# Gated recurrence and retention block followed by a product-key expert layer

A Trainium2 kernel in Tile, and a series of changes to it. Each change is traced through the code, then its result is given.

The front builds normalised channel-major activations as high and low parts, runs eight 128-channel recurrence blocks beside four retention heads, merges them and writes the token-major residual to `x1d`. TensorE does most large products through `mm3`, three matmuls per pair of split operands. ScalarE and VectorE make the splits and gates, and Tile derives all waits from the tiles' accesses. The expert layer writes dense weights for the first 384 tokens to `wd` and computes activation rows in `s_stage`; rows below `SPILL` go to DRAM and the others stay in `RING` slots. A closing loop over 128 rows multiplies each row by its weights and accumulates into `outs` in PSUM, while the generator `gen` handles the last 128 tokens and `finish` normalises and stores each group.

## The inputs

The reference program's inputs, by name, type and shape:

~~~text
x: float32 [1, 512, 1024]
c: float32 [1, 1024]
ctx: float32 [1, 256, 1024]
c_ctx: float32 [1024]
mod_w: float32 [1, 1024, 6144]
mod_b: float32 [1, 6144]
norm1_g: float32 [1, 1024]
norm2_g: float32 [1, 1024]
w_in: float32 [1, 1024, 7168]
ret_decay: float32 [1, 2, 4]
conv_w: float32 [1, 4, 1024]
conv_b: float32 [1, 1024]
lru_wa: float32 [1, 2, 8, 128, 128]
lru_ba: float32 [1, 2, 1024]
lru_wx: float32 [1, 2, 8, 128, 128]
lru_bx: float32 [1, 2, 1024]
lru_lambda: float32 [1, 2, 1024]
w_ret_out: float32 [1, 1024, 1024]
w_lru_out: float32 [1, 1024, 1024]
w_out: float32 [1, 1024, 1024]
peer_wq: float32 [1, 1024, 1024]
peer_keys: float32 [1, 8, 2, 128, 64]
peer_u: float32 [1, 16384, 1024]
peer_v: float32 [1, 16384, 1024]
final_g: float32 [1024]
~~~

## The kernel

This version passes the check below. Parts that the changes do not touch are left out, as marked.

~~~python
import math
from contextlib import ExitStack
import numpy as np
import concourse.bass as bass
import concourse.tile as tile
from concourse import mybir
from concourse._compat import with_exitstack
from concourse.masks import make_identity
F32 = mybir.dt.float32
F32R = mybir.dt.float32r
F16 = mybir.dt.float16
I32 = mybir.dt.int32
U32 = mybir.dt.uint32
AF = mybir.ActivationFunctionType
OP = mybir.AluOpType
AX = mybir.AxisListType
PSUM = bass.MemoryType.PSUM
D = 1024
KT = 8
NX = 512
NC_ = 256
NT = NX + NC_
EPS = 1e-6
H = 8
TOPK = 16
ROWLEN = [16, 8, 5, 4, 3, 2, 2, 2] + [1] * 8
STARTS = [sum(ROWLEN[:a]) for a in range(16)]
NCAND = sum(ROWLEN)
COLS = {}
# ... lines 30 to 34 left out
NCOLS = _n
DT = 384
SPILL, RING = 57, 9
GFIRST, GSTEPS, SSTEPS = 10, 252, 116
HELD = 4
AHEAD = 2
NROW = 4
TORD = (0, 1, 3, 2)
HG = 4
WG = 16
NG_ = DT // WG
WI = 8
@with_exitstack
def block_kernel(ctx: ExitStack, tc: tile.TileContext, A):
    nc = tc.nc
    V, S, PE, G, SY = nc.vector, nc.scalar, nc.tensor, nc.gpsimd, nc.sync
    def f(ap):
        return ap.bitcast(F32)
    def split(hi, lo, src):
        S.activation(hi, src, AF.Copy)
        V.tensor_tensor(lo, src, f(hi), op=OP.subtract)
    def mm3(out, wh, wl, xh, xl, start, stop):
        PE.matmul(out, wh, xh, start=start, stop=False)
        PE.matmul(out, wh, xl, start=False, stop=False)
        PE.matmul(out, wl, xh, start=False, stop=stop)
    const = ctx.enter_context(tc.tile_pool(name="const", bufs=1, reuse_waits="tile"))
    hp = ctx.enter_context(tc.tile_pool(name="hp", bufs=1, reuse_waits="tile"))
    dram = ctx.enter_context(tc.tile_pool(name="dram", bufs=1, space=bass.MemoryType.DRAM))
    front = ExitStack()
    wst = ctx.enter_context(tc.tile_pool(name="wst", bufs=2, reuse_waits="tile"))
    wsp = ctx.enter_context(tc.tile_pool(name="wsp", bufs=4, reuse_waits="tile"))
    psa = ExitStack()
    psA = psa.enter_context(tc.tile_pool(name="psA", bufs=3, space=PSUM, reuse_waits="tile"))
    def psum(cols=512, name="ps"):
        if cols > 512:
            return psA.tile([128, 1024], F32, name=name, tag="ps2")
        return psA.tile([128, 512], F32, name=name, tag="ps1", bufs=2)
    def load_split(src, st, sp):
        n, m = src.shape[1:]
        w = st.tile([128, n, m], F32, name="w", tag="w")
        SY.dma_start(w, src)
        wh = sp.tile([128, n, m], F32R, name="wh", tag="wh")
        wl = sp.tile([128, n, m], F32R, name="wl", tag="wl")
        split(wh, wl, w)
        return wh, wl
# ... lines 80 to 91 left out
    def prefetch(n):
        while plan and len(ahead) < n:
            ahead.append(load_split(plan.pop(0), wst, wsp))
    def wtile():
        prefetch(1)
        w = ahead.pop(0)
        prefetch(AHEAD)
        return w
    cols = const.tile([128, NCOLS], F32, name="cols")
    SY.dma_start(cols, A["cols"])
    def col(name, i=0, n=1):
        o, w = COLS[name]
        return cols[:, o + i:o + i + n]
    ident = const.tile([128, 128], F32, name="ident")
    make_identity(nc, ident)
    onesf = const.tile([128, 128], F32, name="onesf")
    V.memset(onesf, 1.0)
    mean256 = const.tile([128, 128], F32, name="mean256")
    S.activation(mean256, onesf, AF.Copy, scale=1.0 / 256)
    scol = const.tile([128, KT, 2], F32, name="scol")
# ... lines 112 to 115 left out
    mod1 = const.tile([128, KT, 2, 2], F32, name="mod1")
    modb1 = const.tile([128, KT, 2], F32, name="modb1")
    V.tensor_copy(modb1, col("mod_b", 0, 16).rearrange("p (q k) -> p k q", q=2))
    mod2 = const.tile([128, 32], F32, name="mod2")
    scal1 = const.tile([128, KT, 2], F32, name="scal1")
    hh = hp.tile([128, KT, NX], F32R, name="hh", tag="hh")
    hl = hp.tile([128, KT, NX], F32R, name="hl", tag="hl")
    mid = front.enter_context(tc.tile_pool(name="mid", bufs=1, reuse_waits="tile"))
    hcp = ExitStack()
    hc_ = hcp.enter_context(tc.tile_pool(name="hc", bufs=1, reuse_waits="tile"))
    ch = hc_.tile([128, KT, NC_], F32R, name="ch")
    cl = hc_.tile([128, KT, NC_], F32R, name="cl")
    sstk = ExitStack()
    st = sstk.enter_context(tc.tile_pool(name="start", bufs=1, reuse_waits="tile"))
    c2 = st.tile([2, D], F32, name="c2")
    SY.dma_start(c2, A["c2"])
    t2 = st.tile([2, D], F32, name="t2", tag="mscr")
# ... lines 133 to 135 left out
    sel = st.tile([2, 2, 128], F32, name="sel")
    V.tensor_copy(sel, ident[:2, :2].unsqueeze(2).to_broadcast([2, 2, 128]))
    m1 = mid.tile([128, 2, 2 * D], F32, name="m1")
# ... lines 139 to 144 left out
    xT = mid.tile([128, KT, NX], F32, name="xT", tag="m0")
    for k in range(0, KT, 4):
        SY.dma_start(xT[:, k:k + 4], A["xT"][:, k:k + 4])
    rstd = st.tile([128, NT], F32, name="rstd")
    def inv_rms(src, o, n):
        ps = psum(n if n == NX else D, name="ps_ss")
        ssq = st.tile([128, NX], F32, name="ssq")
        S.activation(ssq[:, :n], src[:, 0], AF.Square)
        for k in range(1, KT):
            sq = st.tile([128, NX], F32, name="sq", bufs=2)
# ... lines 155 to 161 left out
    def mod_load(k):
        if k < NROW:
            mw = st.tile([128, KT, 256], F32, name="mw", bufs=2)
            SY.dma_start(mw, A["mod_a"][k])
        else:
            mw = st.tile([128, 2, D], F32, name="mwc", bufs=4)
            SY.dma_start(mw, A["mod_c"][k - NROW])
        return mw
    def mod_rows1(k, mw, pr):
        for q in range(KT):
            PE.matmul(pr[:2, :256], scol[:, q], mw[:, q], start=q == 0, stop=q == KT - 1)
        row = st.tile([2, 256], F32, name="row", bufs=2)
        S.activation(row, pr[:2, :256], AF.Copy)
        for p in range(2):
            t = PE.transpose(pr[:, 256 + 2 * p:258 + 2 * p], row[:, 128 * p:128 * p + 128], ident[:2, :2])
        m = mod1[:, k]
        V.tensor_tensor(m, pr[:, 256:260].rearrange("p (q s) -> p q s", q=2), modb1[:, k].unsqueeze(2).to_broadcast([128, 2, 2]), op=OP.add)
        V.scalar_tensor_tensor(scal1[:, k], m[:, 1], 1.0, col("n1g", k).to_broadcast([128, 2]), op0=OP.add, op1=OP.mult)
        return t
    def mod_dots(k, mw, s):
        m = mod1[:, k]
        for p in range(2):
            scr = st.tile([128, D], F32, name="mscr")
            V.scalar_tensor_tensor(scr, mw[:, p], 1.0, crow[:, s], op0=OP.mult, op1=OP.mult, accum_out=m[:, p, s:s + 1])
        V.tensor_tensor(m[:, :, s], m[:, :, s], modb1[:, k], op=OP.add)
        V.scalar_tensor_tensor(scal1[:, k, s:s + 1], m[:, 1, s:s + 1], 1.0, col("n1g", k), op0=OP.add, op1=OP.mult)
    def normed(src, n, s, k, h_, l_):
        xn = st.tile([128, NX], F32, name="xn", bufs=2)
        shift = mod1[:, k, 0, s:s + 1]
        V.scalar_tensor_tensor(xn[:, :n], src[:, k], scal1[:, k, s:s + 1], rstd[:, s * NX:s * NX + n], op0=OP.mult, op1=OP.mult)
        S.activation(h_[:, k], xn[:, :n], AF.Identity, bias=shift)
        V.scalar_tensor_tensor(l_[:, k], xn[:, :n], shift, f(h_[:, k]), op0=OP.add, op1=OP.subtract)
    inv_rms(xT, 0, NX)
    KORD = (0, 4, 1, 2, 5, 6, 3, 7)
# ... lines 196 to 212 left out
    spin = const.tile([128, 24], F32, name="spin")
    V.tensor_copy(spin[:, 0:16], col("lam", 0, 16))
    SY.dma_start(spin[:, 16:24], A["rd"].to_broadcast([128, 8]))
    sp = const.tile([128, 24], F32, name="sp")
    sp_w = const.tile([128, 24], F32, name="sp_w")
    sp_z = const.tile([128, 24], F32, name="sp_z")
    sp_q = const.tile([128, 24], F32, name="sp_q")
# ... lines 220 to 232 left out
    sp4 = const.tile([128, 16], F32, name="sp4")
    V.tensor_scalar(sp4, sp[:, 0:16], 4.0, None, op0=OP.mult)
    nsp4 = const.tile([128, 16], F32, name="nsp4")
    V.tensor_scalar(nsp4, sp[:, 0:16], -4.0, None, op0=OP.mult)
    hb = const.tile([128, 32], F32, name="hb")
    V.tensor_scalar(hb, col("ba", 0, 32), 0.5, None, op0=OP.mult)
    epsc = const.tile([128, 1], F32, name="epsc")
    V.memset(epsc, EPS)
    lgam = const.tile([128, 8], F32, name="lgam")
    V.tensor_scalar(lgam, sp[:, 16:24], -1.0, None, op0=OP.mult)
    nlgam = sp[:, 16:24]
    lg768 = const.tile([128, 4], F32, name="lg768")
# ... lines 245 to 252 left out
    eg = front.enter_context(tc.tile_pool(name="eg", bufs=1, reuse_waits="tile", side="right"))
    lru = mid.tile([128, KT, NX], F32, name="lru", tag="m0")
    ret = mid.tile([128, KT, NX], F32, name="ret", tag="m1")
    def proj_ctx(out, wh, wl):
        for k in range(KT):
            mm3(out[:, NX:NT], wh[:, k], wl[:, k], ch[:, k], cl[:, k], k == 0, k == KT - 1)
    def proj(out, wh, wl, xh=None, xl=None, ctx_too=False):
        xh, xl = (hh, hl) if xh is None else (xh, xl)
        for k in range(KT):
            mm3(out[:, :NX], wh[:, k], wl[:, k], xh[:, k], xl[:, k], k == 0, k == KT - 1)
        if ctx_too:
            proj_ctx(out, wh, wl)
    def lru_in(c, pu, pp):
        u = lp.tile([128, NT], F32, name="u")
# ... lines 267 to 274 left out
        uh = lp.tile([128, NT], F32R, name="uh")
        ul = lp.tile([128, NT], F32R, name="ul")
        split(uh, ul, u)
        x5 = lp.tile([128, NX], F32, name="x5", tag="q")
        S.activation(x5, pp, AF.Copy)
        g5 = lp.tile([128, NX], F32, name="g5")
# ... lines 281 to 286 left out
    def lru_scan(c, u, uh, ul, g5):
        gwh, gwl = wtile()
        roots = lp.tile([128, 2, NT], F32, name="roots")
        decays, ins = [], []
        for d in range(2):
            gates = []
            for q in range(2):
# ... lines 294 to 296 left out
                gt = roots[:, d] if q == 0 else lp.tile([128, NT], F32, name="gi", bufs=2)
# ... lines 298 to 301 left out
            a = lp.tile([128, NT], F32, name="a", bufs=2)
            q = lp.tile([128, NT], F32, name="q")
# ... lines 304 to 322 left out
    def rope_split(hi, lo, p, scale=1.0):
        x = rp.tile([128, NX], F32, name="rx", tag="P", bufs=2)
        t = rp.tile([128, NX], F32, name="rt", bufs=1)
        S.activation(x, p[:, :NX], AF.Copy, scale=scale)
        for a in (0, 64):
            b = 64 - a
            V.tensor_tensor(t[a:a + 64], x[b:b + 64], ssin[b:b + 64], op=OP.mult)
        V.tensor_tensor(x, x, cos, op=OP.mult)
        V.tensor_tensor(x, x, t, op=OP.add)
        split(hi, lo, x)
    def head(h):
        sx = rp.tile([128, 896], F32, name="sx")
        sc = rp.tile([128, 640], F32, name="sc")
        def distance(n, base):
            t = rp.tile([128, n], F32, name="dist", tag="rt", bufs=1)
            G.iota(t, pattern=[[1, n]], base=base, channel_multiplier=-1, allow_small_or_imprecise_dtypes=True)
            return t
# ... lines 340 to 342 left out
        t1 = rp.tile([128, 128], F32, name="dt1", tag="P", bufs=2)
        t2 = rp.tile([128, 128], F32, name="dt2", tag="P", bufs=2)
# ... lines 345 to 350 left out
        for i in (0, 320):
            t1 = rp.tile([128, 320], F32, name="dt1", tag="P", bufs=2)
# ... lines 353 to 357 left out
        kh = rp.tile([128, NT], F32R, name="kh")
        kl = rp.tile([128, NT], F32R, name="kl")
        rope_split(kh[:, :NX], kl[:, :NX], pk)
        split(kh[:, NX:], kl[:, NX:], pk[:, NX:NT])
        qh = rp.tile([128, NX], F32R, name="qh")
        ql = rp.tile([128, NX], F32R, name="ql")
        rope_split(qh, ql, pq, 128.0 ** -0.5)
        yield
        vh = rp.tile([128, 6, 256], F32R, name="vh")
        vl = rp.tile([128, 6, 256], F32R, name="vl")
        wv = [wtile() for i in range(2)]
        for t2 in range(3):
# ... lines 370 to 376 left out
            vm = rp.tile([128, 2], F32, name="vm", bufs=2)
# ... lines 378 to 385 left out
        for j in range(6):
            pS = psum(name="pS")
            mm3(pS, kh[:, 128 * j:128 * j + 128], kl[:, 128 * j:128 * j + 128], qh, ql, True, True)
            P = rp.tile([128, NX], F32, name="P", bufs=2)
# ... lines 390 to 394 left out
            Ph = rp.tile([128, NX], F32R, name="Ph", bufs=2)
            Pl = rp.tile([128, NX], F32R, name="Pl", bufs=2)
# ... lines 397 to 402 left out
        for m in range(2):
            sq = rp.tile([128, NX], F32, name="osq", tag="P", bufs=2)
# ... lines 405 to 408 left out
        def gated(m):
            pp = psum(name="p3")
            proj(pp, *wtile())
            g3 = rp.tile([128, NX], F32, name="g3", tag="P", bufs=2)
            S.activation(g3, pp, AF.Tanh, scale=0.5)
            V.scalar_tensor_tensor(g3, g3, 1.0, pp, op0=OP.add, op1=OP.mult)
            return g3
# ... lines 416 to 418 left out
        mean = rp.tile([128, NX], F32, name="mean", tag="rt", bufs=1)
# ... lines 420 to 422 left out
        for m, tag in enumerate(("qh", "ql")):
            d.append(rp.tile([128, NX], F32, name=f"d{m}", tag=tag))
# ... lines 425 to 430 left out
    def gate_tanh(c, g, pool=None):
        pg = psum(D if pool is None else NX, name="pgm")
        proj(pg, *wtile())
        gates[c, g] = (pool or eg).tile([128, NX], F32, name=f"t{g}", tag=f"t{g + 1}" if pool else f"t{c}{g}")
        S.activation(gates[c, g], pg[:, :NX], AF.Tanh, scale=0.5)
    with ExitStack() as es:
        lps = ExitStack()
        lp = lps.enter_context(tc.tile_pool(name="lp", bufs=1, reuse_waits="tile", side="right"))
        rp = es.enter_context(tc.tile_pool(name="rp", bufs=1, reuse_waits="tile"))
        cos = rp.tile([128, NX], F32, name="cos")
        ssin = rp.tile([128, NX], F32, name="ssin")
        SY.dma_start(cos, A["cos"])
        SY.dma_start(ssin, A["ssin"])
        for h in range(4):
            hd = head(h)
            next(hd)
            if h == 0:
# ... lines 448 to 450 left out
                proj_ctx(pk, *first[2])
            else:
                pu, pp, pk, pq = psum(NT, name="pu"), psum(name="p5"), psum(NT, name="pk"), psum(name="pq")
                proj(pu, *wtile(), ctx_too=True)
                proj(pp, *wtile())
                li = lru_in(2 * h, pu, pp)
                proj(pk, *wtile(), ctx_too=True)
                proj(pq, *wtile())
            hd.send((pk, pq))
            lru_scan(2 * h, *li)
            next(hd)
            pu, pp = psum(NT, name="pu"), psum(name="p5")
            proj(pu, *wtile(), ctx_too=True)
            proj(pp, *wtile())
            li = lru_in(2 * h + 1, pu, pp)
            next(hd)
            lru_scan(2 * h + 1, *li)
            if h == 3:
                lps.close()
                lm = front.enter_context(tc.tile_pool(name="lm", bufs=1, reuse_waits="tile", side="right"))
                lruh = lm.tile([128, KT, NX], F32R, name="lruh")
                lrul = lm.tile([128, KT, NX], F32R, name="lrul")
                for c in range(KT):
                    split(lruh[:, c], lrul[:, c], lru[:, c])
            next(hd)
            if h == 3:
                for c, g in early:
                    gate_tanh(c, g)
            next(hd, None)
    hcp.close()
    g1c, sh2, sc2, g2c = (mod2[:, 8 * i:8 * i + 8] for i in range(4))
    scal2 = const.tile([128, KT], F32, name="scal2")
    x1d = dram.tile([128, 4, D], F32, name="x1d")
    with ExitStack() as es:
        mg = es.enter_context(tc.tile_pool(name="mg", bufs=2, reuse_waits="tile"))
        modb = mg.tile([128, 4, D], F32, name="modb", tag="x1", bufs=1)
        scrow = modb[:, 0]
        SY.dma_start(scrow, A["c_row"].to_broadcast([128, D]))
        def silu_row():
            t = modb[:, 1]
            S.activation(t, scrow, AF.Tanh, scale=0.5)
            V.tensor_scalar(t, t, 1.0, 0.5, op0=OP.add, op1=OP.mult)
            V.tensor_tensor(scrow, scrow, t, op=OP.mult)
        def mod_rows(j0):
            for j in range(j0, j0 + 4):
                mw = modb[:, 1 + j % 3]
                SY.dma_start(mw, A["mod_t"][j])
                V.scalar_tensor_tensor(mw, mw, 1.0, scrow, op0=OP.mult, op1=OP.mult, accum_out=mod2[:, j:j + 1])
        silu_row()
        reth = mg.tile([128, KT, NX], F32R, name="reth", bufs=1)
        retl = mg.tile([128, KT, NX], F32R, name="retl", bufs=1)
        for c in range(KT):
            split(reth[:, c], retl[:, c], ret[:, c])
        yh = mid.tile([128, KT, NX], F32R, name="yh", tag="m0")
        yl = mid.tile([128, KT, NX], F32R, name="yl", tag="m1")
        for c in range(KT):
            for g, (sh_, sl_) in ((1, (lruh, lrul)), (0, (reth, retl))):
                if (c, g) not in early:
                    gate_tanh(c, g, mg)
                t = gates[c, g]
                pm = psum(name="pmm")
# ... lines 512 to 514 left out
            V.tensor_tensor(t1, t1, t2, op=OP.add)
            V.tensor_scalar(t1, t1, 0.5, None, op0=OP.mult)
            split(yh[:, c], yl[:, c], t1)
            if c < 4:
                mod_rows(8 * c)
# ... lines 520 to 522 left out
        psa.close()
        psS = ctx.enter_context(tc.tile_pool(name="psS", bufs=2, space=PSUM, reuse_waits="tile"))
        psw = ExitStack()
        psW = psw.enter_context(tc.tile_pool(name="psW", bufs=1, space=PSUM, reuse_waits="tile"))
        def ps_of(name, pool):
            if pool is psS:
                return psS.tile([128, 512], F32, name=name, tag="pS")
            return psW.tile([128, 512], F32, name=name, tag="pps", bufs=2)
        wo = []
        for q, (pool, th, tl) in enumerate(((lm, "lruh", "lrul"), (mg, "reth", "retl"))):
            wo.append([pool.tile([128, 4, KT, 128], F32R, name=f"wo{t}", tag=t, bufs=1) for t in (th, tl)])
            for c in range(4):
                w = wst.tile([128, KT, 128], F32, name="w", tag="w")
                SY.dma_start(w, A["w_out"][4 * q + c])
                split(wo[q][0][:, c], wo[q][1][:, c], w)
        x1 = mg.tile([128, KT, NX], F32, name="x1", tag="x1", bufs=1)
        h2h = hp.tile([128, KT, NX], F32R, name="h2h", tag="hh")
        h2l = hp.tile([128, KT, NX], F32R, name="h2l", tag="hl")
        HN = NX // 2
        for hf in range(2):
            if hf:
                wqs = [load_split(A["wq"][i], wst, wsp) for i in range(HG)]
            tk = slice(HN * hf, HN * hf + HN)
            ps = ps_of("ps_ss2", psW)
            for c in range(KT):
                pm = ps_of("pout", psS)
                wh, wl = (t[:, c % 4] for t in wo[c // 4])
                for k in range(KT):
                    mm3(pm[:, :HN], wh[:, k], wl[:, k], yh[:, k, tk], yl[:, k, tk], k == 0, k == KT - 1)
                xc = mg.tile([128, HN], F32, name="xc")
                SY.dma_start(xc, A["xT"][:, c, tk])
                V.scalar_tensor_tensor(x1[:, c, tk], pm[:, :HN], g1c[:, c:c + 1], xc, op0=OP.mult, op1=OP.add)
                sq = mg.tile([128, HN], F32, name="sq2", tag="t1") if c else mg.tile([128, HN], F32, name="ssq", bufs=1)
                S.activation(sq, x1[:, c, tk], AF.Square)
                if c == 0:
                    ssq = sq
                else:
                    V.tensor_tensor(ssq, ssq, sq, op=OP.add)
            PE.matmul(ps[:, :HN], onesf, ssq, start=True, stop=True)
            rstd = mg.tile([128, HN], F32, name="rstd2", bufs=1)
            V.tensor_scalar(rstd, ps[:, :HN], 1.0 / D, EPS, op0=OP.mult, op1=OP.add)
            S.activation(rstd, rstd, AF.Sqrt)
            V.reciprocal(rstd, rstd)
            for c in range(KT):
                t1 = mg.tile([128, HN], F32, name="t1")
                V.scalar_tensor_tensor(t1, x1[:, c, tk], scal2[:, c:c + 1], rstd, op0=OP.mult, op1=OP.mult)
                S.activation(h2h[:, c, tk], t1, AF.Identity, bias=sh2[:, c:c + 1])
                V.scalar_tensor_tensor(h2l[:, c, tk], t1, sh2[:, c:c + 1], f(h2h[:, c, tk]), op0=OP.add, op1=OP.subtract)
            for c in range(KT):
                pt = ps_of("ptok", psW)
                for q in range(2):
                    PE.transpose(pt[:, 128 * q:128 * q + 128], x1[:, c, HN * hf + 128 * q:HN * hf + 128 * q + 128], ident)
                xt = mg.tile([128, 2, 128], F32, name="xt", tag="xt")
                S.activation(xt, pt[:, :HN].rearrange("p (t n) -> p t n", t=2), AF.Copy)
                SY.dma_start(x1d[:, 2 * hf:2 * hf + 2, 128 * c:128 * c + 128], xt)
    front.close()
    LOW = -3.0e38
    ndt = DT // 128
    pb = ctx.enter_context(tc.tile_pool(name="pb", bufs=1, reuse_waits="tile"))
    wd = dram.tile([128, NG_, 128, WG], F32, name="wd")
    def top16(vals, idx, src, scr):
        V.max(vals[:, 0:8], src)
        V.max_index(idx[:, 0:8], vals[:, 0:8], src)
        V.match_replace(scr, vals[:, 0:8], src, LOW)
        V.max(vals[:, 8:16], scr)
        V.max_index(idx[:, 8:16], vals[:, 8:16], scr)
    def top_keys(pool, lists, s, h):
        vals, idx = lists
        for p in range(2):
            scr = pool.tile([128, 128], F32, name="tscr", bufs=2)
            top16(vals[:, h, p], idx[:, h, p], s[:, p], scr)
    def top_pairs(pool, lists, **big):
        vals, idx = lists
        cand = pool.tile([128, H, NCAND], F32, name="cand")
        for a in range(8):
            V.tensor_tensor(cand[:, :, STARTS[a]:STARTS[a] + ROWLEN[a]], vals[:, :, 1, :ROWLEN[a]],
                            vals[:, :, 0, a:a + 1].to_broadcast([128, H, ROWLEN[a]]), op=OP.add)
        V.tensor_tensor(cand[:, :, 42:50], vals[:, :, 0, 8:16], vals[:, :, 1, 0:1].to_broadcast([128, H, 8]), op=OP.add)
        top = pool.tile([128, H, 16], F32, name="top")
        ci = pool.tile([128, H, 16], U32, name="ci")
        for h in range(H):
            scr = pool.tile([128, NCAND], F32, name="cscr", bufs=2)
            top16(top[:, h], ci[:, h], cand[:, h], scr)
        g = pool.tile([128, H, 16], F32, name="g", bufs=2)
        V.tensor_tensor(g, top, top[:, :, 0:1].to_broadcast([128, H, 16]), op=OP.subtract)
        S.activation(g, g, AF.Exp)
        gs = pool.tile([128, H], F32, name="gs")
        V.tensor_reduce(gs, g, axis=AX.X, op=OP.add)
        V.reciprocal(gs, gs)
        gk = pool.tile([128, 16, H], F32, name="gk", bufs=2)
        V.tensor_tensor(gk.rearrange("p k h -> p h k"), g, gs.unsqueeze(2).to_broadcast([128, H, 16]), op=OP.mult)
        lst = pool.tile([128, 2, 16, H], F16, name="lst")
        V.tensor_copy(lst.rearrange("p q m h -> p h q m"), idx)
        dif = pool.tile([128, 2, 16, H], F16, name="dif")
        V.tensor_copy(dif[:, :, 0], lst[:, :, 0])
        V.tensor_tensor(dif[:, :, 1:], lst[:, :, 1:], lst[:, :, :15], op=OP.subtract)
        cf = pool.tile([128, 16, H], F16, name="cf")
        V.tensor_copy(cf.rearrange("p k h -> p h k"), ci)
        e1 = pool.tile([128, 16, H], F32, name="e1", bufs=2)
        e2 = pool.tile([128, 16, H], F32, name="e2", bufs=2)
        def total(out, prod, w):
            n = w // 2
            while n > 1:
                V.tensor_tensor(prod[:, :n], prod[:, :n], prod[:, n:2 * n], op=OP.add)
                n //= 2
            V.tensor_tensor(out, prod[:, 0], prod[:, 1], op=OP.add)
        for k0, w in ((0, 8), (8, 16)):
            def at(x, n):
                return x[:, :n].unsqueeze(2).to_broadcast([128, n, 8, H])
            def work(name, n, bufs=1):
                return pool.tile([128, 16, 8, H], F16, name=name, **(big or dict(bufs=bufs)))[:, :n]
            ck = cf[:, k0:k0 + 8]
            mask, prod = work("mask", w), work("prod", w, 2)
            V.tensor_tensor(mask, ck.unsqueeze(1).to_broadcast([128, w, 8, H]), at(starts, w), op=OP.is_ge)
            V.tensor_tensor(prod, mask, at(dif[:, 0], w), op=OP.mult)
            total(e1[:, k0:k0 + 8], prod, w)
            prod = work("prod", 8, 2)
            V.tensor_tensor(prod, mask[:, :8], at(nlens, 8), op=OP.mult)
            b = pool.tile([128, 8, H], F16, name="b", bufs=2)
# ... lines 642 to 645 left out
            mask, prod = work("mask", w), work("prod", w, 2)
            V.tensor_tensor(mask, b.unsqueeze(1).to_broadcast([128, w, 8, H]), at(ranks, w), op=OP.is_ge)
            V.tensor_tensor(prod, mask, at(dif[:, 1], w), op=OP.mult)
            total(e2[:, k0:k0 + 8], prod, w)
        return gk, e1, e2
    ranks = pb.tile([128, 16, H], F16, name="ranks")
    starts = pb.tile([128, 16, H], F16, name="starts")
    nlens = pb.tile([128, 16, H], F16, name="nlens")
    for m in range(16):
        G.memset(ranks[:, m], float(m))
        G.memset(starts[:, m], float(STARTS[m]))
        G.memset(nlens[:, m], -float(ROWLEN[m - 1]) if m else 0.0)
    def key_lists(pool, t):
        return pool.tile([128, H, 2, 16], F32, name=f"vals{t}"), pool.tile([128, H, 2, 16], U32, name=f"idx{t}")
    sd = dram.tile([128, H, 2, 128], F32, name="sd")
    acc = pb.tile([128, D], F32, name="acc")
    fgr = pb.tile([128, D], F32, name="fgr")
    SY.dma_start(fgr, A["fg"].to_broadcast([128, D]))
    g2r = pb.tile([128, D], F32, name="g2r")
    for n in range(2):
        pg = psS.tile([128, 512], F32, name="pg2", tag="pS")
        for c in range(4):
            dg = pb.tile([128, 128], F32, name="dg")
            V.tensor_scalar(dg, ident, g2c[:, 4 * n + c:4 * n + c + 1], None, op0=OP.mult)
            PE.matmul(pg[:, 128 * c:128 * c + 128], onesf, dg, start=True, stop=True)
        S.activation(g2r[:, 512 * n:512 * n + 512], pg, AF.Copy)
    gd = dram.tile([128, SPILL, DT], F32, name="gd")
    Gs = {}
    def s_stage(j):
        ps = psS.tile([128, 512], F32, name="pS")
        uh, ul = load_split(A["uT"][j], wst, wsp)
        for k in range(KT):
            mm3(ps[:, :DT], uh[:, k], ul[:, k], h2h[:, k, :DT], h2l[:, k, :DT], k == 0, k == KT - 1)
        gt = pb.tile([128, DT], F32, name="gt", bufs=RING)
        S.activation(gt, ps[:, :DT], AF.Gelu_apprx_tanh)
        if j < SPILL:
            SY.dma_start(gd[:, j], gt)
        else:
            Gs[j] = gt
    s_next = 0
    def s_more(n=1):
        nonlocal s_next
        for _ in range(n):
            if s_next < 128:
                s_stage(s_next)
                s_next += 1
    gpx = ExitStack()
    gp = gpx.enter_context(tc.tile_pool(name="gp", bufs=1, reuse_waits="tile"))
    act = gp.tile([128, 128], F32, name="act")
    gg = gp.tile([128, 128], F32, name="gg")
    ei = gp.tile([128, 128], I32, name="ei")
    h2t = gp.tile([128, D], F32, name="h2t")
    def gather_prep(pool):
        lists = key_lists(pool, ndt)
        for h in range(H):
            s = pool.tile([128, 2, 128], F32, name="sc", bufs=4)
            SY.dma_start(s, sd[:, h])
            top_keys(pool, lists, s, h)
        g, e1, e2 = top_pairs(pool, lists)
        ef = pool.tile([128, H, 16], F32, name="ef")
        V.scalar_tensor_tensor(ef, e1, 128.0, e2, op0=OP.mult, op1=OP.add)
        V.tensor_copy(ei, ef.rearrange("p a b -> p (a b)"))
        S.activation(gg, g.rearrange("p a b -> p (a b)"), AF.Copy)
        for n in range(2):
            pt = psW.tile([128, 512], F32, name="pt", tag="pq", bufs=4)
# ... lines 711 to 715 left out
    def gather_rows():
        for j in range(128):
            row = gp.tile([128, D], F32, name="row", bufs=4)
# ... lines 719 to 724 left out
        for j in range(128):
            row = gp.tile([128, D], F32, name="row", bufs=4)
# ... lines 727 to 733 left out
    with ExitStack() as es:
        p1 = es.enter_context(tc.tile_pool(name="p1", bufs=1, reuse_waits="tile"))
        lists = [key_lists(p1, t) for t in range(ndt)]
        kw = p1.tile([128, H, 256], F32, name="kw", tag="stg", bufs=2)
        SY.dma_start(kw, A["keys"].rearrange("h p k -> p h k"))
        HN = NX // 2
        for h0 in range(0, H, HG):
            ws = [load_split(A["wq"][h0 + i], wst, wsp) for i in range(HG)] if h0 else wqs
            s_more(1)
            pqs = [psW.tile([128, 512], F32, name="ppq", tag="pq", bufs=4) for _ in range(HG)]
            for hf in range(2):
# ... lines 745 to 748 left out
                for i, pq in enumerate(pqs):
                    h = h0 + i
                    q = p1.tile([128, HN], F32, name="pqf", tag="ohB", bufs=2)
                    S.activation(q, pq[:, HN * hf:HN * hf + HN], AF.Copy)
                    pS = psW.tile([128, 512], F32, name="pps", bufs=2)
                    for tt in range(2):
                        t = 2 * hf + tt
                        PE.matmul(pS[:, 256 * tt:256 * tt + 256], q[:, 128 * tt:128 * tt + 128], kw[:, h], start=True, stop=True)
                        s = p1.tile([128, 2, 128], F32, name="sc", bufs=4)
# ... lines 758 to 762 left out
        iof = p1.tile([128, 128], F32, name="iof")
        G.iota(iof, pattern=[[1, 128]], base=0, channel_multiplier=0, allow_small_or_imprecise_dtypes=True)
        iota = p1.tile([128, 128, 2], F16, name="iota")
        V.tensor_copy(iota, iof.unsqueeze(2).to_broadcast([128, 128, 2]))
        iota8 = iota.unsqueeze(1).to_broadcast([128, 8, 128, 2])
        SC = 2.0 ** 14
        slots = gslot = done = 0
        gen = None
        for t in TORD:
# ... lines 772 to 777 left out
            for src in (e1, e2, g):
                pt = psW.tile([128, 512], F32, name="pt", tag="pq", bufs=4)
                PE.transpose(pt[:, :128], src.rearrange("p a b -> p (a b)"), ident)
                tr.append(pt)
            e1T = p1.tile([128, 128], F16, name="e1T")
            e2T = p1.tile([128, 128], F16, name="e2T")
            ghT = p1.tile([128, 128], F16, name="ghT")
            glT = p1.tile([128, 128], F16, name="glT")
# ... lines 786 to 789 left out
            for tg in range(128 // WG):
                stg = p1.tile([128, 128, WG], F32, name="stg", bufs=2)
                for t0 in range(0, WG, 16):
                    o = tg * WG + t0
                    B = p1.tile([128, 8, 128, 2], F16, name="ohB", bufs=2)
                    Ah = p1.tile([128, 8, 128, 2], F16, name="ohAh", bufs=2)
                    Al = p1.tile([128, 8, 128, 2], F16, name="ohAl", bufs=2)
                    def tok(x):
                        return x[:, o:o + 16].rearrange("p (g i) -> p g i", i=2).unsqueeze(2).to_broadcast([128, 8, 128, 2])
# ... lines 799 to 802 left out
                    for q in range(4):
                        pw = psW.tile([128, 4, 128], F32, name="pw", tag="pq", bufs=4)
                        for i in range(4):
# ... lines 806 to 808 left out
                            PE.matmul(pw[:, i], B[:, xg, :, xi], Al[:, xg, :, xi], start=False, stop=True)
                        S.activation(stg[:, :, t0 + 4 * q:t0 + 4 * q + 4], pw.rearrange("p t i -> p i t"), AF.Copy, scale=1.0 / SC)
                    slots += 1
                    s_more((SPILL + RING - 1) * slots // NG_ - s_next)
                SY.dma_start(wd[:, t * (128 // WG) + tg], stg)
                if gen:
                    gslot += 1
                    with tc.issue_after(paced.ins):
                        while done < GFIRST * gslot // (8 * (ndt - TORD.index(ndt))):
                            done += 1
                            next(gen)
    psw.close()
    psO = ctx.enter_context(tc.tile_pool(name="psO", bufs=1, space=PSUM, reuse_waits="tile"))
    ph = gpx.enter_context(tc.tile_pool(name="ph", bufs=1, reuse_waits="tile"))
    outs = [psO.tile([128, D], F32, name=f"po{t}") for t in range(ndt)]
    def finish(t, src, xt):
        xo = gp.tile([128, D], F32, name="xo", tag="row", bufs=4)
        ss = gp.tile([128, 2], F32, name="ss", bufs=4)
        hs = [slice(512 * n, 512 * n + 512) for n in range(2)]
        for n, o in enumerate(hs):
            V.tensor_tensor(xo[:, o], src[:, o], g2r[:, o], op=OP.mult)
            V.tensor_tensor(xo[:, o], xo[:, o], xt[:, o], op=OP.add)
            S.activation(xt[:, o], xo[:, o], AF.Square, accum_out=ss[:, n:n + 1])
        V.tensor_tensor(ss[:, 0:1], ss[:, 0:1], ss[:, 1:2], op=OP.add)
        S.activation(ss[:, 0:1], ss[:, 0:1], AF.Sqrt, scale=1.0 / D, bias=epsc)
        V.reciprocal(ss[:, 0:1], ss[:, 0:1])
        for o in hs:
            V.scalar_tensor_tensor(xo[:, o], xo[:, o], ss[:, 0:1], fgr[:, o], op0=OP.mult, op1=OP.mult)
            SY.dma_start(A["out"][0, 128 * t:128 * t + 128, o], xo[:, o])
    def load_x1(t):
        if t in (1, 2):
            xt = ph.tile([128, D], F32, name="xt", tag="vw", bufs=2)
        else:
            xt = gp.tile([128, D], F32, name="xt", tag="row", bufs=4)
        SY.dma_start(xt, x1d[:, t])
        return xt
    wts = {}
    NR = 128 - SPILL
    order, q = [], 0
    for i in range(NR):
        order.append(SPILL + i)
        while q < SPILL * (i + 1) // NR:
            order.append(q)
            q += 1
    s_first = s_next
    last = []
    for n_, j in enumerate(order):
        ring = j >= SPILL
        while s_next < min(128, s_first + (128 - s_first) * (n_ + 1) // SSTEPS) or (ring and s_next <= j):
            s_more()
        if ring:
            a = Gs.pop(j)
        else:
            a = ph.tile([128, DT], F32, name="gr", bufs=2)
            SY.dma_start(a, gd[:, j])
        if j // WI not in wts:
            wt = ph.tile([128, NG_, WI, WG], F32, name="wt" if ring else "wu", bufs=2 if ring else 1)
            SY.dma_start(wt, wd[:, :, j // WI * WI:j // WI * WI + WI, :])
            wts[j // WI] = wt
        wt = wts[j // WI]
        ah, al = (ph.tile([128, DT], F32R, name=f"a{m}", bufs=HELD) for m in "hl")
        if n_ < 128 - HELD:
            v = ph.tile([128, D], F32, name="vw", bufs=2)
            SY.dma_start(v, A["v"][128 * j:128 * j + 128])
            vh, vl = (ph.tile([128, D], F32R, name=f"vw{m}", bufs=2) for m in "hl")
            split(vh, vl, v)
        else:
            vh, vl = (t.rearrange("p n m -> p (n m)") for t in
                      load_split(A["v"][128 * j:128 * j + 128].rearrange("p (n m) -> p n m", m=128), wst, wsp))
        af = ph.tile([128, DT], F32, name="af")
        paced = V.tensor_tensor(af.rearrange("p (g t) -> p g t", t=WG), a.rearrange("p (g t) -> p g t", t=WG), wt[:, :, j % WI], op=OP.mult)
        split(ah, al, af)
        last.append((ah, al, vh, vl))
        if n_ == 127 - HELD:
            with tc.issue_after(paced.ins):
                S.activation(gp.tile([128, 1], F32, name="ws"), epsc, AF.Sqrt)
        if n_ < 128 - HELD or n_ == 127:
            for t in range(ndt):
                for n in range(2):
                    for i, (ah, al, vh, vl) in enumerate(last):
                        mm3(outs[t][:, 512 * n:512 * n + 512], ah[:, 128 * t:128 * t + 128], al[:, 128 * t:128 * t + 128],
                            vh[:, 512 * n:512 * n + 512], vl[:, 512 * n:512 * n + 512], n_ == 0, n_ == 127 and i == HELD - 1)
                if n_ == 127:
                    finish(t, outs[t], load_x1(t))
            last = []
        with tc.issue_after(paced.ins):
            while gen and done < GFIRST + GSTEPS * (n_ + 1) // 128:
                done += 1
                if next(gen, 1):
                    gen = None
                    finish(ndt, acc, load_x1(ndt))
    gpx.close()
def layouts(x, c, ctx, c_ctx, mod_w, mod_b, norm1_g, norm2_g, w_in, ret_decay, conv_w, conv_b,
            lru_wa, lru_ba, lru_wx, lru_bx, lru_lambda, w_ret_out, w_lru_out, w_out,
            peer_wq, peer_keys, peer_u, peer_v, final_g):
    def cm(v):
        return np.asarray(v).reshape(-1, 128).T
    def chan(t):
        return np.asarray(t).T.reshape(KT, 128, -1).transpose(1, 0, 2)
    def wt(w, n=128):
        w = np.asarray(w)
        return w.reshape(KT, 128, -1, n).transpose(2, 1, 0, 3)
    w_in = np.asarray(w_in)[0]
    mod_w = np.asarray(mod_w)[0]
# ... lines 913 to 922 left out
    w_qk = w_in[:, :1024].reshape(D, 8, 2, 2, 32).transpose(0, 1, 3, 2, 4).reshape(D, 1024)
    return dict(
        xT=chan(x[0]), cT=chan(ctx[0]),
        cols=np.concatenate([cm(c[0]), cm(c_ctx), cm(norm1_g[0]), cm(norm2_g[0]), cm(mod_b[0]), cm(conv_w[0]),
# ... lines 927 to 940 left out
def kernel(**inputs):
# ... lines 942 to 945 left out
    for name, a in layouts(**inputs).items():
        arrays[f"in_{name}_dram"] = a = np.ascontiguousarray(a)
        aps[name] = nc.dram_tensor(f"in_{name}_dram", a.shape, mybir.dt.from_np(a.dtype), kind="ExternalInput").ap()
    aps["out"] = nc.dram_tensor("out_0_dram", (1, NX, D), F32, kind="ExternalOutput").ap()
# ... lines 950 to 954 left out
~~~

## The check

Each version is built for the chip and then run in the instruction-level simulator with its race detector on. The run must end, and the outputs must be finite and agree with the reference within bounds. A version can fail by a data race (a PSUM bank conflict among them), a semaphore race, a deadlock, NaN or inf, wrong values, a read of memory that it has not written, or a refusal by the build. The simulator fills memory that was never written with NaN and refuses most reads of bytes that still belong to an earlier tile. Tile gives a tile its slot at its first write; tiles of one tag take their slots in the order in which the code first writes them, while other ready work may be reordered; a deadlock over slots is found when the kernel is built.

## Change 1, to the kernel above

~~~diff
--- before.py
+++ after.py
@@ -866,28 +866,24 @@
             SY.dma_start(wt, wd[:, :, j // WI * WI:j // WI * WI + WI, :])
             wts[j // WI] = wt
         wt = wts[j // WI]
-        ah, al = (ph.tile([128, DT], F32R, name=f"a{m}", bufs=HELD) for m in "hl")
-        if n_ < 128 - HELD:
-            v = ph.tile([128, D], F32, name="vw", bufs=2)
-            SY.dma_start(v, A["v"][128 * j:128 * j + 128])
-            vh, vl = (ph.tile([128, D], F32R, name=f"vw{m}", bufs=2) for m in "hl")
-            split(vh, vl, v)
-        else:
-            vh, vl = (t.rearrange("p n m -> p (n m)") for t in
-                      load_split(A["v"][128 * j:128 * j + 128].rearrange("p (n m) -> p n m", m=128), wst, wsp))
+        v = ph.tile([128, D], F32, name="vw", bufs=2)
+        SY.dma_start(v, A["v"][128 * j:128 * j + 128])
+        vh, vl = (ph.tile([128, D], F32R, name=f"vw{m}", bufs=2) for m in "hl")
+        ah, al = (ph.tile([128, DT], F32R, name=f"a{m}", bufs=2) for m in "hl")
+        split(vh, vl, v)
         af = ph.tile([128, DT], F32, name="af")
         paced = V.tensor_tensor(af.rearrange("p (g t) -> p g t", t=WG), a.rearrange("p (g t) -> p g t", t=WG), wt[:, :, j % WI], op=OP.mult)
         split(ah, al, af)
         last.append((ah, al, vh, vl))
-        if n_ == 127 - HELD:
+        if n_ == 125:
             with tc.issue_after(paced.ins):
                 S.activation(gp.tile([128, 1], F32, name="ws"), epsc, AF.Sqrt)
-        if n_ < 128 - HELD or n_ == 127:
+        if n_ != 126:
             for t in range(ndt):
                 for n in range(2):
                     for i, (ah, al, vh, vl) in enumerate(last):
                         mm3(outs[t][:, 512 * n:512 * n + 512], ah[:, 128 * t:128 * t + 128], al[:, 128 * t:128 * t + 128],
-                            vh[:, 512 * n:512 * n + 512], vl[:, 512 * n:512 * n + 512], n_ == 0, n_ == 127 and i == HELD - 1)
+                            vh[:, 512 * n:512 * n + 512], vl[:, 512 * n:512 * n + 512], n_ == 0, n_ == 127 and i == 1)
                 if n_ == 127:
                     finish(t, outs[t], load_x1(t))
             last = []
~~~

The change drops the batch of `HELD` closing rows, loads every `v` through `ph`, cuts `ah` and `al` to two slots each, and batches only the last two rows. Two things are to be checked: whether two slots of `a{m}` and `vw{m}` cover every entry that `last` holds at once, and whether the stop flag with `i == 1` falls on the final matmul of each accumulation in `outs`.

`last` is cleared at every row except `n_ == 126`, so rows 0 to 125 are flushed with one entry each and row 127 finds two, rows 126 and 127. A row makes one tile of each of `ah`, `al`, `vwh` and `vwl`, and each of these tags has `bufs=2`. Row 126 takes the slots of row 124 and row 127 those of row 125. The matmuls that read rows 124 and 125 are written in those rows' own flushes and need nothing from rows 126 or 127, so both pairs come free. The `v` tiles in the two `vw` slots are read only by `split(vh, vl, v)`, after which `load_x1(1)` and `load_x1(2)` can take them.

For each `t` and `n` the innermost loop is `enumerate(last)`. At row 127, `i == 0` is row 126 and `i == 1` is row 127, and `mm3` passes `stop` to its third matmul only. That is the last of 128 × 3 = 384 matmuls into that 512-column bank. `start` is set once, at `n_ == 0`. Each bank is therefore closed by its true final term before `finish` reads it.

Verdict: it passes the check.

Result: the version passed the check.

## Change 2, on top of change 1

This one passes the check and is taken as given; a later change starts from it.

~~~diff
--- before.py
+++ after.py
@@ -34,9 +34,8 @@
     _n += _w
 NCOLS = _n
 DT = 384
-SPILL, RING = 57, 9
-GFIRST, GSTEPS, SSTEPS = 10, 252, 116
-HELD = 4
+SPILL, RING = 52, 14
+GFIRST, GSTEPS, SSTEPS = 10, 252, 124
 AHEAD = 2
 NROW = 4
 TORD = (0, 1, 3, 2)
@@ -481,6 +480,7 @@
     g1c, sh2, sc2, g2c = (mod2[:, 8 * i:8 * i + 8] for i in range(4))
     scal2 = const.tile([128, KT], F32, name="scal2")
     x1d = dram.tile([128, 4, D], F32, name="x1d")
+    g2d = dram.tile([1, D], F32, name="g2d")
     with ExitStack() as es:
         mg = es.enter_context(tc.tile_pool(name="mg", bufs=2, reuse_waits="tile"))
         modb = mg.tile([128, 4, D], F32, name="modb", tag="x1", bufs=1)
@@ -520,6 +520,7 @@
                 mod_rows(8 * c + 4)
         V.tensor_tensor(mod2, mod2, col("mod_b", 16, 32), op=OP.add)
         V.scalar_tensor_tensor(scal2, sc2, 1.0, col("n2g", 0, 8), op0=OP.add, op1=OP.mult)
+        SY.dma_start(g2d.rearrange("a (k p) -> p (a k)", k=KT), g2c)
         psa.close()
         psS = ctx.enter_context(tc.tile_pool(name="psS", bufs=2, space=PSUM, reuse_waits="tile"))
         psw = ExitStack()
@@ -568,13 +569,18 @@
                 V.scalar_tensor_tensor(t1, x1[:, c, tk], scal2[:, c:c + 1], rstd, op0=OP.mult, op1=OP.mult)
                 S.activation(h2h[:, c, tk], t1, AF.Identity, bias=sh2[:, c:c + 1])
                 V.scalar_tensor_tensor(h2l[:, c, tk], t1, sh2[:, c:c + 1], f(h2h[:, c, tk]), op0=OP.add, op1=OP.subtract)
-            for c in range(KT):
+            for c in range(0, KT, 2):
                 pt = ps_of("ptok", psW)
-                for q in range(2):
-                    PE.transpose(pt[:, 128 * q:128 * q + 128], x1[:, c, HN * hf + 128 * q:HN * hf + 128 * q + 128], ident)
-                xt = mg.tile([128, 2, 128], F32, name="xt", tag="xt")
-                S.activation(xt, pt[:, :HN].rearrange("p (t n) -> p t n", t=2), AF.Copy)
-                SY.dma_start(x1d[:, 2 * hf:2 * hf + 2, 128 * c:128 * c + 128], xt)
+                for i in range(2):
+                    for q in range(2):
+                        o = 128 * (2 * q + i)
+                        PE.transpose(pt[:, o:o + 128], x1[:, c + i, HN * hf + 128 * q:HN * hf + 128 * q + 128], ident)
+                if c < 6:
+                    xt = eg.tile([128, 2, 256], F32, name="xt", tag=("t01", "t00", "t11")[c // 2])
+                else:
+                    xt = mg.tile([128, 2, 256], F32, name="xt", tag="xt", bufs=1)
+                S.activation(xt, pt.rearrange("p (t n) -> p t n", t=2), AF.Copy)
+                SY.dma_start(x1d[:, 2 * hf:2 * hf + 2, 128 * c:128 * c + 256], xt)
     front.close()
     LOW = -3.0e38
     ndt = DT // 128
@@ -659,16 +665,6 @@
         return pool.tile([128, H, 2, 16], F32, name=f"vals{t}"), pool.tile([128, H, 2, 16], U32, name=f"idx{t}")
     sd = dram.tile([128, H, 2, 128], F32, name="sd")
     acc = pb.tile([128, D], F32, name="acc")
-    fgr = pb.tile([128, D], F32, name="fgr")
-    SY.dma_start(fgr, A["fg"].to_broadcast([128, D]))
-    g2r = pb.tile([128, D], F32, name="g2r")
-    for n in range(2):
-        pg = psS.tile([128, 512], F32, name="pg2", tag="pS")
-        for c in range(4):
-            dg = pb.tile([128, 128], F32, name="dg")
-            V.tensor_scalar(dg, ident, g2c[:, 4 * n + c:4 * n + c + 1], None, op0=OP.mult)
-            PE.matmul(pg[:, 128 * c:128 * c + 128], onesf, dg, start=True, stop=True)
-        S.activation(g2r[:, 512 * n:512 * n + 512], pg, AF.Copy)
     gd = dram.tile([128, SPILL, DT], F32, name="gd")
     Gs = {}
     def s_stage(j):
@@ -844,6 +840,7 @@
         return xt
     wts = {}
     NR = 128 - SPILL
+    spilled = [*range(SPILL // WI * WI, SPILL), *range(SPILL // WI * WI)]
     order, q = [], 0
     for i in range(NR):
         order.append(SPILL + i)
@@ -876,6 +873,9 @@
         split(ah, al, af)
         last.append((ah, al, vh, vl))
         if n_ == 125:
+            g2r, fgr = (wst.tile([128, KT, 128], F32, name=nm, tag="w").rearrange("p n m -> p (n m)") for nm in ("g2r", "fgr"))
+            SY.dma_start(g2r, g2d.to_broadcast([128, D]))
+            SY.dma_start(fgr, A["fg"].to_broadcast([128, D]))
             with tc.issue_after(paced.ins):
                 S.activation(gp.tile([128, 1], F32, name="ws"), epsc, AF.Sqrt)
         if n_ != 126:
~~~

## Change 3, on top of change 2

~~~diff
--- before.py
+++ after.py
@@ -34,7 +34,7 @@
     _n += _w
 NCOLS = _n
 DT = 384
-SPILL, RING = 52, 14
+SPILL, RING = 57, 9
 GFIRST, GSTEPS, SSTEPS = 10, 252, 124
 AHEAD = 2
 NROW = 4
@@ -480,7 +480,6 @@
     g1c, sh2, sc2, g2c = (mod2[:, 8 * i:8 * i + 8] for i in range(4))
     scal2 = const.tile([128, KT], F32, name="scal2")
     x1d = dram.tile([128, 4, D], F32, name="x1d")
-    g2d = dram.tile([1, D], F32, name="g2d")
     with ExitStack() as es:
         mg = es.enter_context(tc.tile_pool(name="mg", bufs=2, reuse_waits="tile"))
         modb = mg.tile([128, 4, D], F32, name="modb", tag="x1", bufs=1)
@@ -520,7 +519,6 @@
                 mod_rows(8 * c + 4)
         V.tensor_tensor(mod2, mod2, col("mod_b", 16, 32), op=OP.add)
         V.scalar_tensor_tensor(scal2, sc2, 1.0, col("n2g", 0, 8), op0=OP.add, op1=OP.mult)
-        SY.dma_start(g2d.rearrange("a (k p) -> p (a k)", k=KT), g2c)
         psa.close()
         psS = ctx.enter_context(tc.tile_pool(name="psS", bufs=2, space=PSUM, reuse_waits="tile"))
         psw = ExitStack()
@@ -665,6 +663,16 @@
         return pool.tile([128, H, 2, 16], F32, name=f"vals{t}"), pool.tile([128, H, 2, 16], U32, name=f"idx{t}")
     sd = dram.tile([128, H, 2, 128], F32, name="sd")
     acc = pb.tile([128, D], F32, name="acc")
+    fgr = pb.tile([128, D], F32, name="fgr")
+    SY.dma_start(fgr, A["fg"].to_broadcast([128, D]))
+    g2r = pb.tile([128, D], F32, name="g2r")
+    for n in range(2):
+        pg = psS.tile([128, 512], F32, name="pg2", tag="pS")
+        for c in range(4):
+            dg = pb.tile([128, 128], F32, name="dg")
+            V.tensor_scalar(dg, ident, g2c[:, 4 * n + c:4 * n + c + 1], None, op0=OP.mult)
+            PE.matmul(pg[:, 128 * c:128 * c + 128], onesf, dg, start=True, stop=True)
+        S.activation(g2r[:, 512 * n:512 * n + 512], pg, AF.Copy)
     gd = dram.tile([128, SPILL, DT], F32, name="gd")
     Gs = {}
     def s_stage(j):
@@ -840,7 +848,6 @@
         return xt
     wts = {}
     NR = 128 - SPILL
-    spilled = [*range(SPILL // WI * WI, SPILL), *range(SPILL // WI * WI)]
     order, q = [], 0
     for i in range(NR):
         order.append(SPILL + i)
@@ -873,9 +880,6 @@
         split(ah, al, af)
         last.append((ah, al, vh, vl))
         if n_ == 125:
-            g2r, fgr = (wst.tile([128, KT, 128], F32, name=nm, tag="w").rearrange("p n m -> p (n m)") for nm in ("g2r", "fgr"))
-            SY.dma_start(g2r, g2d.to_broadcast([128, D]))
-            SY.dma_start(fgr, A["fg"].to_broadcast([128, D]))
             with tc.issue_after(paced.ins):
                 S.activation(gp.tile([128, 1], F32, name="ws"), epsc, AF.Sqrt)
         if n_ != 126:
~~~

The change returns `SPILL, RING` to 57, 9 and builds `g2r` and `fgr` early in `pb` again, keeping the paired `xt` transposes and `SSTEPS` at 124. Two things are to be checked: whether the `wt` tile for rows 56 to 63 can stay live until row 56 reads it, and whether nine `gt` slots cover what `s_more` produces ahead of use.

With `SPILL` at 57, `NR` is 71, and row 56 is appended only when `SPILL * (i + 1) // NR` reaches 57, at `i` = 70, so it is `order[127]`. Row 57 at `n_ == 0` loads rows 56 to 63 as `wts[7]` under the two-slot tag `wt`, and row 56 finds that entry in `wts`. This tile keeps one slot throughout. Groups 8 to 15 pass through the other slot: ring rows ascend, so the last reader of a group is written before the next group's load and needs nothing from it. Groups 0 to 6 ascend through the single `wu` slot in the same manner.

`(SPILL + RING - 1) * slots // NG_` ends at 65, so rows 57 to 64, eight `gt` tiles, are live at the start. At step `n_` production stands at no more than 65 + 63·(`n_` + 1)//124, and at least 71·`n_`/128 ring rows have already been used. The live count is at most 8 + 0.51·(`n_` + 1) − 0.55·`n_`, below nine.

`fgr` and `g2r` are written in `pb` before the row loop, so every `finish` finds them.

Verdict: it passes the check.

Result: the version passed the check.

## Change 4, on top of change 1

~~~diff
--- before.py
+++ after.py
@@ -875,15 +875,15 @@
         paced = V.tensor_tensor(af.rearrange("p (g t) -> p g t", t=WG), a.rearrange("p (g t) -> p g t", t=WG), wt[:, :, j % WI], op=OP.mult)
         split(ah, al, af)
         last.append((ah, al, vh, vl))
-        if n_ == 125:
+        if n_ == 127 - HELD:
             with tc.issue_after(paced.ins):
                 S.activation(gp.tile([128, 1], F32, name="ws"), epsc, AF.Sqrt)
-        if n_ != 126:
+        if n_ < 128 - HELD or n_ == 127:
             for t in range(ndt):
                 for n in range(2):
                     for i, (ah, al, vh, vl) in enumerate(last):
                         mm3(outs[t][:, 512 * n:512 * n + 512], ah[:, 128 * t:128 * t + 128], al[:, 128 * t:128 * t + 128],
-                            vh[:, 512 * n:512 * n + 512], vl[:, 512 * n:512 * n + 512], n_ == 0, n_ == 127 and i == 1)
+                            vh[:, 512 * n:512 * n + 512], vl[:, 512 * n:512 * n + 512], n_ == 0, n_ == 127 and i == HELD - 1)
                 if n_ == 127:
                     finish(t, outs[t], load_x1(t))
             last = []
~~~

The change makes the closing batch, the early `Sqrt` activation and the stop flag depend on `HELD` again, leaving two slots each for `a{m}` and `vw{m}`. Two things are to be checked: whether the slots of `ah`, `al`, `vh` and `vl` cover all entries that `last` keeps until row 127, and whether `i == HELD - 1` marks the final matmul of each accumulation in `outs`.

`HELD` is 4 in the version it starts from. The condition `n_ < 128 - HELD or n_ == 127` flushes rows 0 to 123 singly and then nothing until row 127, so `last` must keep four entries, rows 124 to 127. Each entry pins one tile of `ah`, `al`, `vwh` and `vwl`, and each tag has two slots.

Rows 124 and 125 fill both `vwh` slots. For row 126, `S.activation(hi, src, AF.Copy)` inside `split(vh, vl, v)` is the first write of a third tile and waits for row 124's. That one is released only after its matmuls in all six `t`, `n` regions at row 127. The first region's `i == 2` matmul, which reads row 126's `vh`, is written before the second region's `i == 0`; the TensorE page of the Trainium skill says the engine keeps matmuls in program order, and here that order is taken to be the written one. So the slot waits for the flush and the flush for the slot. `ah` closes the same circle, which keeps the only `af` slot from row 127, and the unsplit `v` of rows 126 and 127 hold both `vw` slots against `load_x1(1)`.

With four entries `i == HELD - 1` would mark the final matmul, but the schedule never gets there.

Verdict: it deadlocks.

Result: the version deadlocked.

~~~text
DeadlockException: Deadlock detected!
Tile vwh_18011 (needed by I-18015, InstActivation from kernel.py::54) is waiting for a slot of tag 'vwh' (without tag= or offset=, a tile's tag is its name) of pool 'ph' (bufs=2); all of that tag's slots are held by vwh_17958, vwh_17982.
Tile xt_18100 (needed by I-18101, InstDMACopy from kernel.py::843) is waiting for a slot of tag 'vw' of pool 'ph' (bufs=2); all of that tag's slots are held by vw_18009, vw_18023.
Tile af_18031 (needed by I-18032, InstTensorTensor from kernel.py::875) is waiting for a slot of tag 'af' (without tag= or offset=, a tile's tag is its name) of pool 'ph' (bufs=1); all of that tag's slots are held by af_18017.
[cut]
~~~
